# A change to a kernel

A Trainium2 kernel in Tile. Each change is traced through the code before it is run; then its result is given, and at the end why.

## The inputs

From the reference program:

~~~python
D_MODEL = 1024
BATCH = 1
SEQ = 1024
DEPTH = 2
GRID_W = 64
CTX_LEN = 256
N_MOD = 6
EPS = 1e-6
MLA_HEADS = 8
MLA_NOPE = 64
MLA_ROPE = 32
MLA_V = 64
MLA_Q_LORA = 256
MLA_KV_LORA = 128
ROPE_BASE = 10000.0
Q_BLOCK = 128
CONV_CH = 256
CONV_K = 31
HY_CH = 256
HY_ORDER = 2
HY_SHORT_K = 3
HY_EMB = 33
HY_BANDS = 16
HY_HID = 64
HY_DECAY_SLOW = 3.07
HY_DECAY_FAST = 15.35
MLA_OUT = MLA_HEADS * MLA_V
MIX_WIDTH = MLA_OUT + CONV_CH + HY_CH
OFF_KV = MLA_Q_LORA
OFF_CONV = OFF_KV + MLA_KV_LORA + MLA_ROPE
OFF_HY = OFF_CONV + 2 * CONV_CH
IN_COLS = OFF_HY + (HY_ORDER + 1) * HY_CH
N_EXPERTS = 16
EXPERT_FF = 1024
CAPACITY_FACTOR = 2
kernel_name = 'hybrid_mla_conformer_hyena_ec_block'
~~~

The reference program's inputs, by name, type and shape:

~~~text
x: float32 [1, 1024, 1024]
c: float32 [1, 1024]
ctx: float32 [1, 256, 1024]
c_ctx: float32 [1024]
mod_w: float32 [2, 1024, 6144]
mod_b: float32 [2, 6144]
norm1_g: float32 [2, 1024]
w_in: float32 [2, 1024, 1696]
q_a_g: float32 [2, 256]
w_q_b: float32 [2, 256, 768]
kv_a_g: float32 [2, 128]
w_kv_b: float32 [2, 128, 1024]
conv_dw_w: float32 [2, 31, 256]
conv_dw_b: float32 [2, 256]
conv_ln_g: float32 [2, 256]
conv_ln_b: float32 [2, 256]
hy_short_w: float32 [2, 3, 768]
hy_short_b: float32 [2, 768]
hy_w1: float32 [2, 33, 64]
hy_b1: float32 [2, 64]
hy_w2: float32 [2, 64, 64]
hy_b2: float32 [2, 64]
hy_w3: float32 [2, 64, 1024]
hy_sin_freq: float32 [2, 2, 64]
hy_decay: float32 [2, 256]
hy_skip: float32 [2, 2, 256]
group_norm_g: float32 [2, 1024]
w_out: float32 [2, 1024, 1024]
norm2_g: float32 [2, 1024]
router_w: float32 [2, 1024, 16]
w_gate: float32 [2, 16, 1024, 1024]
w_up: float32 [2, 16, 1024, 1024]
w_down: float32 [2, 16, 1024, 1024]
final_norm_g: float32 [1024]
~~~

## The kernel

This version passes the check below. Parts that the changes do not touch are left out, as marked.

~~~python
import math
from contextlib import ExitStack
from types import SimpleNamespace
import numpy as np
import concourse.bass as bass
import concourse.tile as tile
from concourse import bacc as _bacc
from concourse import mybir
from concourse.bass_utils import run_bass_kernel_spmd as _run
from concourse.masks import make_identity
F32 = mybir.dt.float32
F32R = mybir.dt.float32r
U32 = mybir.dt.uint32
AF = mybir.ActivationFunctionType
ALU = mybir.AluOpType
AX = mybir.AxisListType
# ... lines 17 to 22 stand in the diff
def _bc(ap, n):
    return bass.AP(tensor=ap.tensor, offset=ap.offset, ap=[[0, n]] + [list(x) for x in ap.ap])
def lap(parts):
    before = iter(())
    for part in parts:
        for late in part:
            yield
            if next(before, None):
                yield
            if late:
                break
        for _ in before:
            yield
        before = part
    for _ in before:
        yield
class Kernel:
    def __init__(self, nc, tc, A, out, es, dbg=None):
        self.nc, self.tc, self.A, self.out, self.dbg = nc, tc, A, out, dbg or {}
        self.T, self.S, self.V, self.G = nc.tensor, nc.scalar, nc.vector, nc.gpsimd
        self.pp = None
        self.dp = es.enter_context(tc.tile_pool(name="dram", bufs=1, space=bass.MemoryType.DRAM))
        self.cp = es.enter_context(tc.tile_pool(name="const", bufs=1))
        self.n = 0
    def pool(self, es, name, bufs=2):
        return es.enter_context(self.tc.tile_pool(name=name, bufs=bufs, reuse_waits="tile"))
    def banks(self, es, **tags):
        assert sum(tags.values()) <= 8
        self.n += 1
        pool = es.enter_context(self.tc.tile_pool(name=f"psum{self.n}", bufs=1, space=bass.MemoryType.PSUM, reuse_waits="tile"))
        def ps(tag, shape=(128, 512)):
            self.n += 1
            return pool.tile(list(shape), F32, name=f"{tag}{self.n}", tag=tag, bufs=tags[tag])
        return ps
    def t(self, pool, shape, dt, tag, bufs=None):
        self.n += 1
        return pool.tile(list(shape), dt, name=f"{tag}_{self.n}", tag=tag, bufs=bufs)
# ... lines 60 to 62 left out
    def hilo(self, hi, lo, src, eng=None):
        self.S.activation(hi, src, AF.Copy)
        (eng or self.V).tensor_tensor(lo, src, hi.bitcast(F32), ALU.subtract)
    def mm3(self, out, ah, al, bh, bl, first, last):
        mm = self.T.matmul
        mm(out, ah, bh, start=first, stop=False, skip_group_check=True)
        mm(out, ah, bl, start=False, stop=False, skip_group_check=True)
        mm(out, al, bh, start=False, stop=last, skip_group_check=True)
    def mm(self, out, a, b, first=True, last=True):
        self.T.matmul(out, a, b, start=first, stop=last, skip_group_check=True)
    def rsqrt(self, out, ss):
        n = out.shape[-1]
        self.G.tensor_scalar(out, ss, EPS, None, ALU.add)
        self.G.tensor_tensor(out, out, self.mhalf[: out.shape[0], :n], ALU.pow)
    def consts(self):
        nc, A, cp = self.nc, self.A, self.cp
# ... lines 79 to 82 left out
        self.ones = self.t(cp, [128, 64], F32, "ones")
        self.V.memset(self.ones, 1.0)
# ... lines 85 to 94 left out
        self.modd = [self.t(d, [6, 2, 1024], F32, f"modd{l}") for l in range(2)]
# ... lines 96 to 98 left out
        self.yd = [[self.t(d, [n, 128, 1280], F32, f"yd{l}{n}") for n in (3, 1, 4)] for l in range(2)]
        self.xd = [self.t(d, [1280 - 256 * l, 1024], F32, f"xd{l}") for l in range(2)]
        self.hd = [self.t(d, [1280 - 256 * l, 1024], F32, f"hd{l}") for l in range(2)]
    def mod(self, l, P, ps):
        nc, A, V = self.nc, self.A, self.V
        w_ = A["mod_w"][l].rearrange("(p k) n -> p k n", k=8)
        for v in range(0, 6, 2):
            acc = ps("macc")
# ... lines 107 to 110 left out
            for j in range(4):
                c = v * 1024 + 512 * j
                nc.scalar.dma_start(b[32 * j:32 * j + 2, :], _bc(A["mod_b"][l, c:c + 512], 2))
                vv, h = v + j // 2, 512 * (j % 2)
                if vv in (1, 4):
                    nc.scalar.dma_start(g[32 * j:32 * j + 2, :], _bc(A["norm1_g" if vv == 1 else "norm2_g"][l, h:h + 512], 2))
            for k in range(8):
                w = self.t(P, [128, 2048], F32, "mw", bufs=3)
                nc.sync.dma_start(w, w_[:, k, v * 1024:v * 1024 + 2048])
                for j in range(4):
                    self.mm(acc[32 * j:32 * j + 32, :], self.cT[:, k, :], w[:, 512 * j:512 * j + 512], k == 0, k == 7)
                yield
            V.tensor_tensor(b, acc, b, ALU.add)
            if v in (0, 4):
                r = slice(64, 128) if v == 0 else slice(0, 64)
                V.scalar_tensor_tensor(b[r], b[r], 1.0, g[r], ALU.add, ALU.mult)
            for j in range(4):
                nc.sync.dma_start(self.modd[l][v + j // 2][:, 512 * (j % 2):512 * (j % 2) + 512], b[32 * j:32 * j + 2, :])
            yield
        self.dump(f"mod{l}", self.modd[l])
    def sin(self, P, out, x, n):
        V = self.V
# ... lines 133 to 137 left out
        c2 = float(_r12(np.float64(2 * math.pi - c1)))
        c3 = 2 * math.pi - c1 - c2
        V.scalar_tensor_tensor(x, k, -c1, x, ALU.mult, ALU.add)
        V.scalar_tensor_tensor(x, k, -c2, x, ALU.mult, ALU.add)
# ... lines 142 to 144 left out
    def filter_taps(self, l, F, P, ps):
        nc, A, S, V, G = self.nc, self.A, self.S, self.V, self.G
# ... lines 147 to 167 left out
        wk = (w1, w2)
        chunks = [(c, min(512, npos - c)) for c in range(0, npos, 512)]
        for k in range(2):
            K = 33 if k == 0 else 64
# ... lines 172 to 184 left out
        for i in range(nts):
# ... lines 186 to 196 left out
            sq = self.t(P, [128, 2, 2, 256], F32, "sq", bufs=2)
# ... lines 198 to 208 left out
    def spectra(self, F, P, ps, jobs, lo_t, nk, units, mats, er_, n, nrm_i):
        nc, A, S, V, G = self.nc, self.A, self.S, self.V, self.G
# ... lines 211 to 230 left out
        for nm, s_, op in (("pe", "p", ALU.add), ("po", "p", ALU.subtract), ("qo", "q", ALU.subtract), ("qe", "q", ALU.add)):
# ... lines 232 to 247 left out
            for un, ex, m, kind, unit in units:
                if un != nm:
                    continue
                W = self.t(P, [128, 2, nk, 128], F32R, "fw", bufs=2)
# ... lines 252 to 267 left out
    def filters(self):
        A = self.A
        with ExitStack() as es:
            M = self.pool(es, "mod", 2)
# ... lines 272 to 300 left out
    def win(self, l, M):
        nc, A, S, V, G = self.nc, self.A, self.S, self.V, self.G
        last = l == 1
        with ExitStack() as es:
            H = self.pool(es, f"hT{l}", 1)
            hh = self.t(H, [128, 8, 1280], F32R, "hTh")
            hl = self.t(H, [128, 8, 1280], F32R, "hTl")
# ... lines 308 to 310 left out
            with ExitStack() as es2:
                P = self.pool(es2, f"qkv{l}", 2)
                ps = self.banks(es2, t=2, q=4, mm=2)
                wh = self.t(P, [128, 8, 448], F32R, "wth", bufs=1)
                wl = self.t(P, [128, 8, 448], F32R, "wtl", bufs=1)
                for k in range(0, 8, 2):
                    wr = self.t(P, [128, 1024], F32, "xin", bufs=4)[:, :896].rearrange("p (k n) -> p k n", k=2)
# ... lines 318 to 323 left out
                for g0, g1 in ((0, 4), (4, 8), (8, 10)):
# ... lines 325 to 327 left out
                    for i in range(g0, g1):
# ... lines 329 to 334 left out
                        junk = self.t(P, [128, 1024], F32, "junk", bufs=1)
                        st = self.t(P, [128, 1], F32, "st", bufs=4)
# ... lines 337 to 354 left out
                    for i in range(g0, g1):
                        p = ps("mm")
# ... lines 357 to 359 left out
                        st = self.t(P, [128, 2], F32, "st2", bufs=4)
# ... lines 361 to 390 left out
            with ExitStack() as es2:
# ... lines 392 to 401 left out
                for m in range(10):
                    wr = self.t(P, [128, 8, 128], F32, "wfr")
                    nc.sync.dma_start(wr, A["w_fm"][l][m])
                    wh = self.t(P, [128, 8, 128], F32R, "wfh")
                    wl = self.t(P, [128, 8, 128], F32R, "wfl")
# ... lines 407 to 409 left out
                        p = ps("mm")
# ... lines 411 to 440 left out
        S, V, G = self.S, self.V, self.G
# ... lines 442 to 454 left out
    def conv(self, l, M, P, ps):
        nc, S, V = self.nc, self.S, self.V
        acc, w2 = M["cacc"], M["cw2"]
# ... lines 458 to 480 left out
    def mla(self, l, M):
        nc, A, S, V, G = self.nc, self.A, self.S, self.V, self.G
        last = l == 1
        with ExitStack() as es:
            P = self.pool(es, f"mla{l}", 2)
            H = self.pool(es, f"hy{l}", 1)
# ... lines 487 to 495 left out
            def fixed(i):
                K = Ks[i]
# ... lines 498 to 505 left out
            def values(i):
                wr = self.t(P, [128, 512], F32, "rd", bufs=1)[:, :256]
                wh, wl = (self.t(P, [128, 2, 128], F32R, f"wq{x}", bufs=1).rearrange("p a b -> p (a b)") for x in "hl")
# ... lines 509 to 517 left out
            def prepare(h):
                K, Q, QC = Ks[h % 2], Qs[h % 2], Cs[h % 2]
# ... lines 520 to 577 left out
    def queries(self, P, ps, l, h, M, Q, QC, tab):
        nc, A, S, V, G = self.nc, self.A, self.S, self.V, self.G
        wr = M["wq"]
        wh = self.t(P, [128, 2, 128], F32R, "wqh", bufs=1)
        wl = self.t(P, [128, 2, 128], F32R, "wql", bufs=1)
# ... lines 583 to 603 left out
    def keys(self, P, ps, l, h, M, K):
        wh, wl = M["wkhl"]
# ... lines 606 to 612 left out
        V = self.V
# ... lines 614 to 633 left out
    def attend(self, P, ps, l, lanes, Vt, kts):
        nc, S, V, G = self.nc, self.S, self.V, self.G
        N = lanes[0][4]
        tail = lanes[0][0] == lanes[1][0] == 7
        st = SimpleNamespace(o=None, sums=[None, None])
        def unit(n, kt):
            u = SimpleNamespace(kt=kt, pts=[None, None], finish=None)
            s = slice(128 * kt, 128 * kt + 128)
            def score(i):
                _, K, Q, c, _, _ = lanes[i]
# ... lines 644 to 680 left out
    def heads(self, l, h, M):
        M["wk"] = self.t(M["pool"], [128, 64], F32, "wk")
        M["wq"] = self.t(M["pool"], [128, 2, 128], F32, "wq")
        self.nc.sync.dma_start(M["wk"], self.A["w_k"][l][h])
        self.nc.sync.dma_start(M["wq"], self.A["w_q"][l][h])
    def hyena(self, l, M, P, ps):
        nc, A, S, V, G = self.nc, self.A, self.S, self.V, self.G
        last = l == 1
# ... lines 689 to 702 left out
        def product(px, gt, u, w, y):
            x = px.rearrange("p (s c) -> p s c", s=2)
            m1 = self.t(P, [128, 2, 256], F32, "m1y", bufs=1)[:, :, :w]
            m2 = self.t(P, [128, 2, 256], F32, "m2y", bufs=1)[:, :, :w]
            re = gt[:, 0:3:2, :] if u == 0 else gt[:, 0:1, :].to_broadcast([128, 2, w])
            V.tensor_tensor(m1, x, re, ALU.mult)
            V.tensor_tensor(m2, x[:, ::-1, :], gt[:, 1:2, :].to_broadcast([128, 2, w]), ALU.mult)
            G.tensor_tensor(m1[:, 0], m1[:, 0], m2[:, 0], ALU.add)
            G.tensor_tensor(m1[:, 1], m1[:, 1], m2[:, 1], ALU.subtract)
            self.hilo(y[0], y[1], m1)
# ... lines 713 to 719 left out
        def halves(o, blk):
            fw, ci, si = ((("C2", "S2"), "C2i", "S2i"), (("C4", "C4"), "C4", "C4"))[blk]
            T = self.t(P, [128, 2, 2, 2, 256], F32R, "hT", bufs=2)
# ... lines 723 to 727 left out
            for ct in range(2):
# ... lines 729 to 732 left out
                else:
                    V.tensor_tensor(small[0][:, ct], f[:, 511:255:-1], f[:, 0:256], ALU.subtract)
                    V.tensor_tensor(small[1][:, ct], g[:, 255::-1], g[:, 256:512], ALU.add)
            for i in range(2):
                p = ps("hx", (128, 2, 256))
                for b in range(2):
                    for ct in range(2):
                        self.T.transpose(p[:, b, 128 * ct:128 * ct + 128], small[i][:, ct, 128 * b:128 * b + 128], self.ident)
                split(T, p, (slice(None), i))
                yield 0
            y = []
            for j in range(2):
                g = load_g(2 * blk + j, self.gd[l], o)
                p = ps("hx")
                c = slice(128 * j, 128 * j + 128)
                for i, nm in enumerate(fw):
                    for b in range(2):
                        self.mm3(p[:, 256 * i:256 * i + 256], D[nm][0][:, b, c], D[nm][1][:, b, c], T[:, 0, b, i], T[:, 1, b, i], b == 0, b == 1)
                y.append(operands())
                product(p, g, 2 * blk + j, 256, y[j])
                yield 0
            for s, Dm in ((0, D[ci]), (1, D[si])):
                acc = ps("ha", (128, 2, 256))
                for j in range(2):
                    yh, yl = y[j]
                    for ct in range(2):
                        c = slice(128 * ct, 128 * ct + 128)
                        self.mm3(acc[:, ct], yh[:, s, c], yl[:, s, c], Dm[0][:, j, :], Dm[1][:, j, :], j == 0 and ct == 0, j == 1)
                for ct in range(2):
                    e, a = EO[:, ct, s], acc[:, ct]
                    if blk == 0:
                        S.activation(e[:, 0:256], a, AF.Copy)
                    elif s == 0:
                        V.tensor_tensor(e[:, 511:255:-1], e[:, 0:256], a, ALU.subtract)
                        V.tensor_tensor(e[:, 0:256], e[:, 0:256], a, ALU.add)
                    else:
                        V.tensor_tensor(e[:, 256:512], a, e[:, 255::-1], ALU.subtract)
                        V.tensor_tensor(e[:, 0:256], e[:, 0:256], a[:, ::-1], ALU.add)
                yield 1
        def whole(o, ct, D):
            T = self.t(P, [128, 2, 4, 2, 128], F32R, "hT", bufs=2)
            for i, src in enumerate((v[:, ct, 0:512], fe[:, ct])):
                p = ps("hx", (128, 4, 128))
                for b in range(4):
                    self.T.transpose(p[:, b, :], src[:, 128 * b:128 * b + 128], self.ident)
                split(T, p, (slice(None), i))
                yield 0
            ys = []
            for j in range(4):
                g = load_g(4 + j, self.gd[l], o, slice(128 * ct, 128 * ct + 128))
                p = ps("hx")[:, 0:256]
                c = slice(128 * j, 128 * j + 128)
                for b in range(4):
                    self.mm3(p, D[b][0][:, 0, c], D[b][1][:, 0, c], T[:, 0, b], T[:, 1, b], b == 0, b == 3)
                if j % 2 == 0:
                    y = operands()
                ys.append([x[:, :, 128 * (j % 2):128 * (j % 2) + 128] for x in y])
                product(p, g, 4 + j, 128, ys[j])
                yield 0
            e, q = EO[:, ct, 0], EO[:, ct, 1]
            for s in range(2):
                acc = ps("ha")
                for j, (yh, yl) in enumerate(ys):
                    self.mm3(acc, yh[:, s], yl[:, s], D[j][0][:, 0], D[j][1][:, 0], j == 0, j == 3)
                if s == 0:
                    V.tensor_tensor(q, q, acc, ALU.add)
                    yield 1
                else:
                    V.tensor_tensor(e, e, acc[:, ::-1], ALU.add)
            y = v[:, ct]
            V.tensor_tensor(y[:, 0:512], e, q, ALU.add)
            V.tensor_tensor(y[:, 1023:511:-1], e, q, ALU.subtract)
            for h in range(2):
                s = slice(512 * h, 512 * h + 512)
# ... lines 807 to 810 left out
        def context(o):
            T = self.t(P, [128, 2, 2, 256], F32R, "hT", bufs=2)
            da, db = table(A["k_dctx"][:, :, 0:3]), table(A["k_dctx"][:, :, 3:6])
            dc = [tuple(x[:, m % 3] for x in (da, db)[m // 3]) for m in range(6)]
            for ct in range(2):
                s = v[:, ct, 1024:1280]
                V.tensor_tensor(cx[:, 0, ct], s[:, 0:128], s[:, 255:127:-1], ALU.add)
                V.tensor_tensor(cx[:, 1, ct], s[:, 0:128], s[:, 255:127:-1], ALU.subtract)
            p = ps("hx", (128, 2, 256))
            for i in range(2):
                for ct in range(2):
                    self.T.transpose(p[:, i, 128 * ct:128 * ct + 128], cx[:, i, ct], self.ident)
            split(T, p, ())
            yield 0
            y = []
            for u, cd, sd, dc_, ds_ in ((0, 0, 1, 0, 1), (1, 2, 3, 1, 0)):
                g = load_g(u, self.gdc, o)
                p = ps("hx")
                for s, m, i in ((0, cd, dc_), (1, sd, ds_)):
                    self.mm3(p[:, 256 * s:256 * s + 256], dc[m][0], dc[m][1], T[:, 0, i], T[:, 1, i], True, True)
                y.append(operands())
                product(p, g, u, 256, y[u])
                yield 0
            pq = ps("ha")
            for u, ic, is_ in ((0, 4, 5), (1, 2, 3)):
                yh, yl = y[u]
                for ct in range(2):
                    c = slice(128 * ct, 128 * ct + 128)
                    for s, m in ((0, ic), (1, is_)):
                        a = 256 * ct + 128 * (s if u == 0 else 1 - s)
                        self.mm3(pq[:, a:a + 128], yh[:, s, c], yl[:, s, c], dc[m][0], dc[m][1], u == 0 and s == 0 and ct == 0, u == 1)
# ... lines 842 to 845 left out
            for ct in range(2):
                a = cx[:, 0, ct]
                S.activation(a, pq[:, 256 * ct + 128:256 * ct + 256], AF.Copy)
# ... lines 849 to 851 left out
                V.tensor_tensor(y[:, 255:127:-1], b, a, ALU.subtract)
                V.tensor_tensor(y, y, x[:, ct], ALU.mult)
            yield 1
        def parts(o):
            for ct in range(2):
                V.tensor_tensor(fe[:, ct], v[:, ct, 511::-1], v[:, ct, 512:1024], ALU.add)
                V.tensor_tensor(v[:, ct, 0:512], v[:, ct, 0:512], v[:, ct, 1023:511:-1], ALU.subtract)
# ... lines 859 to 862 left out
                yield whole(o, ct, D)
            if not last:
                yield context(o)
        for o in range(2):
            yield from lap(parts(o))
        for ct in range(2):
            nc.sync.dma_start(self.yd[l][2][2 + ct][:, :n], v[:, ct, :n])
    def wout(self, l, R):
# ... lines 871 to 931 stand in the diff
                    src = self.xd[0][128 * i:128 * i + 128]
# ... lines 933 to 961 stand in the diff
                        self.T.transpose(p[:, k, :], h.rearrange("p (f k) -> p k f", k=8)[:, 4 * b + k, :], self.ident)
                    S.activation(hT[:, 4 * b:4 * b + 4, :], p, AF.Copy)
                pl = ps("rt")
# ... lines 965 to 978 stand in the diff
        S, V = self.S, self.V
        ts = slice(8, 10) if s else slice(0, 8)
        lg, aff = R["lg"][:, ts, :], R["aff"][:, ts, :]
        n = lg.shape[1]
        mx = self.t(R["pool"], [128, n], F32, f"rmx{s}")
        row = lambda x: x.unsqueeze(2).to_broadcast([128, n, 16])
        V.tensor_reduce(mx, lg, AX.X, ALU.max)
        V.tensor_tensor(aff, lg, row(mx), ALU.subtract)
# ... lines 987 to 989 left out
        V.tensor_tensor(aff, aff, row(mx), ALU.mult)
    def selected(self, R, s):
        G = self.G
        ts = slice(8, 10) if s else slice(0, 8)
        aff, rhs = R["aff"][:, ts, :], R["rhs"][:, ts]
        for j in range(2):
            G.tensor_copy(rhs[:, :, :, j], self.tid[:, ts].unsqueeze(2).to_broadcast(list(aff.shape)))
        G.tensor_copy(rhs[:, :, :, 2], aff)
        G.tensor_tensor(rhs[:, :, :, 3], aff, rhs[:, :, :, 2].bitcast(F32), ALU.subtract)
    def route_ctx(self, R, ps, ar, wk):
        V = self.V
        self.affinities(R, 1)
        p = ps("rt")
        for i in range(2):
            self.T.transpose(p[0:16, 128 * i:128 * i + 128], R["aff"][:, 8 + i, :], self.ident)
        V.tensor_copy(ar, p[0:16, :256])
        m8 = self.t(R["pool"], [16, 8], F32, "m8c")
        for r in range(4):
            V.max(m8, ar if r == 0 else wk)
            V.match_replace(wk, m8, ar if r == 0 else wk, -1.0)
        V.tensor_scalar(wk, wk, -1.0, None, ALU.is_equal)
        V.tensor_tensor_scan(ar, wk, wk, 0.0, ALU.add, ALU.bypass)
        V.tensor_tensor(ar, ar, wk, ALU.mult)
        p = ps("rt")
        for i in range(2):
            self.T.transpose(p[:, 16 * i:16 * i + 16], ar[:, 128 * i:128 * i + 128], self.ident[0:16, 0:16])
        V.tensor_copy(R["slot"][:, 8:10, :].rearrange("p a b -> p (a b)"), p[:, :32])
        self.selected(R, 1)
    def route(self, R, ps, tag, P):
        V = self.V
        self.affinities(R, 0)
        flat = lambda x: x.rearrange("p a b -> p (a b)")
        t = lambda nm, n=128: self.t(P, [128, n], F32, nm, bufs=1)
        ar, wk, so, mv, a, b = (t("ro" + c) for c in "arsmxy")
        p = ps(tag)
        self.T.transpose(p[:, 0:128], flat(R["aff"][:, 0:8, :]), self.ident)
        V.tensor_copy(ar, p[:, 0:128])
        for r in range(16):
            c = slice(8 * r, 8 * r + 8)
            V.max(so[:, c], ar if r == 0 else wk)
            if r < 15:
                V.match_replace(wk, so[:, c], ar if r == 0 else wk, -1.0)
# ... lines 1032 to 1042 left out
        self.mm(p[0:16, 0:128], self.ident[0:32, 16:32], so[0:32])
# ... lines 1044 to 1047 left out
        self.mm(p[:, 0:1], R["same"][0:16, :], th[0:16, 0:1])
        V.tensor_copy(th[:, 1:2], p[:, 0:1])
        V.tensor_scalar(a, ar, th[:, 1:2], None, ALU.is_gt)
        V.tensor_scalar(b, ar, th[:, 1:2], None, ALU.is_equal)
# ... lines 1052 to 1054 left out
        self.mm(p[:, 0:1], R["same"], th[:, 2:3], True, False)
        self.mm(p[:, 0:1], R["before"], th[:, 3:4], False, True)
# ... lines 1057 to 1062 left out
        self.mm(p[:, 0:1], R["before"], th[:, 5:6])
# ... lines 1064 to 1067 left out
        self.T.transpose(p[:, 0:128], mv, self.ident)
        V.tensor_copy(flat(R["slot"][:, 0:8, :]), p[:, 0:128])
        self.selected(R, 0)
    def moe(self, l, R):
        nc, A, S, V, G = self.nc, self.A, self.S, self.V, self.G
        last = l == 1
        with ExitStack() as es:
            P = self.pool(es, f"moe{l}", 2)
            PB = self.pool(es, f"raw{l}", 1)
            PT = self.pool(es, f"top{l}", 1)
            loads = 0
            ps = self.banks(es, acc=6, dt=2) if last else self.banks(es, acc=4, dt=2, cx=2)
            g2 = self.t(P, [128, 1024], F32, "g2l", bufs=1)
            nc.sync.dma_start(g2, _bc(self.modd[l][5, 0], 128))
            if not last:
                g2c = self.t(P, [64, 512], F32, "g2c", bufs=1)
                nc.sync.dma_start(g2c[0:32, :], _bc(self.modd[l][5, 1, 0:512], 32))
                nc.sync.dma_start(g2c[32:64, :], _bc(self.modd[l][5, 1, 512:1024], 32))
            iota = self.t(P, [128, 128], F32, "iota", bufs=1)
            nc.sync.dma_start(iota, A["k_iota"])
            half = self.t(P, [64, 1], F32, "half", bufs=1)
            nc.sync.dma_start(half, A["k_half"])
# ... lines 1090 to 1096 stand in the diff
                                R["slot"][:, 0:8, e:e + 1].to_broadcast([128, 8, 128]), ALU.is_equal)
                p = ps("dt")
                for i in range(8):
                    self.mm(p[:, 0:4], oh[:, i, :], R["rhs"][:, i, e, :], i == 0, i == 7)
                idx = d["idx"] = self.t(P, [128, 1], U32, "idx", bufs=3)
                V.tensor_copy(idx, p[:, 0:1])
                gl = self.t(P, [128, 2], F32, "gl", bufs=2)
                V.tensor_copy(gl, p[:, 2:4])
                d["gate"] = self.t(P, [128, 1], F32, "gate", bufs=3)
# ... lines 1106 to 1108 left out
            def fetch_ctx(e):
                d = E[e]
                p = ps("dt")
                ohc = self.t(P, [128, 2, 64], F32R, "ohc", bufs=1)
                for q in range(2):
                    V.tensor_tensor(ohc[:, :, 32 * q:32 * q + 32], iota[:, 0:32].unsqueeze(1).to_broadcast([128, 2, 32]),
                                    R["slot"][:, 8:10, e:e + 1].to_broadcast([128, 2, 32]), ALU.is_equal)
                for i in range(2):
                    self.mm(p[0:64, 4:8], ohc[:, i, :], R["rhs"][:, 8 + i, e, :], i == 0, i == 1)
                idc = self.t(P, [64, 1], U32, "idc", bufs=2)
                V.tensor_copy(idc, p[0:64, 4:5])
                d["idc2"] = self.t(P, [64, 1], U32, "idc2", bufs=3)
                V.scalar_tensor_tensor(d["idc2"], p[0:64, 4:5], 2.0, half, ALU.mult, ALU.add)
                glc = self.t(P, [64, 2], F32, "glc", bufs=2)
                V.tensor_copy(glc, p[0:64, 6:8])
                d["gatec"] = self.t(P, [64, 1], F32, "gatec", bufs=3)
                G.tensor_tensor(d["gatec"], glc[:, 0:1], glc[:, 1:2], ALU.add)
                d["xgc"] = self.t(P, [32, 1024], F32, "xgc", bufs=1)
                G.indirect_dma_start(d["xgc"], None, self.hd[l], bass.IndirectOffsetOnAxis(ap=idc[0:32, :], axis=0))
            def tokens(e):
                d = E[e]
                xh = self.t(P, [128, 8, 128], F32R, "xh")
                xl = self.t(P, [128, 8, 128], F32R, "xl")
                for b in range(2):
                    p = ps("dt", (128, 4, 128))
                    for k in range(4):
# ... lines 1135 to 1141 stand in the diff
                d["xc"] = self.t(P, [128, 8, 32], F32, "xcT")
                p = ps("dt")
                for k in range(8):
                    self.T.transpose(p[:, 32 * k:32 * k + 32], d["xgc"].rearrange("p (f k) -> p k f", k=8)[:, k, :], self.ident[0:32, 0:32])
                S.activation(d["xc"].rearrange("p a b -> p (a b)"), p[:, 0:256], AF.Copy)
# ... lines 1147 to 1156 stand in the diff
                for kk in range(4):
                    wh = self.t(P, [128, 1024], F32R, "mwh", bufs=4 if last else 6)
                    wl = self.t(P, [128, 1024], F32R, "mwl", bufs=4 if last else 6)
                    self.hilo(wh, wl, w[:, kk, :], G if kk < early else V)
                    k = 4 * kh + kk
                    for c in range(2):
                        d = slice(512 * c, 512 * c + 512)
                        self.mm3(accs[c], x[0][:, k, :], x[1][:, k, :], wh[:, d], wl[:, d], k == 0, k == 7)
            def raw(e, m, kh):
                return E[e]["raw"][m + (2 * kh if e == 0 else 0)]
            def up(e, kh, m):
                d = E[e]
                if kh == 0:
                    d.setdefault("acc", []).append([ps("acc") for _ in range(2)])
                if e > 0:
                    if m == 0:
                        d["raw"] = []
                    d["raw"].append(weights(("w_gate", "w_up")[m], e, kh))
                product(raw(e, m, kh), kh, d["x"], d["acc"][m], (4, 2)[m] if e == 0 and kh == 0 else 0)
            def up_ctx(e, kh):
                d = E[e]
                if kh == 0:
                    d["pc"] = ps("cx")
                for kk in range(4):
                    k = 4 * kh + kk
                    for m in range(2):
                        for c in range(2):
                            r = 32 * (2 * m + c)
                            self.mm(d["pc"][r:r + 32, :], d["xc"][:, k, :], raw(e, m, kh)[:, kk, 512 * c:512 * c + 512], k == 0, k == 7)
            def hidden(e):
                d = E[e]
                h = self.t(P, [128, 1024], F32, "hff", bufs=1)
                for c in range(2):
                    s = slice(512 * c, 512 * c + 512)
                    sg = self.t(P, [128, 512], F32, "sg")
                    S.activation(sg, d["acc"][0][c], AF.Silu)
                    V.tensor_tensor(h[:, s], sg, d["acc"][1][c], ALU.mult)
                hh = self.t(P, [128, 8, 128], F32R, "hh2", bufs=1)
                hl = self.t(P, [128, 8, 128], F32R, "hl2", bufs=1)
                for b in range(2):
                    p = ps("dt", (128, 4, 128))
                    for k in range(4):
                        self.T.transpose(p[:, k, :], h.rearrange("p (f k) -> p k f", k=8)[:, 4 * b + k, :], self.ident)
                    self.hilo(hh[:, 4 * b:4 * b + 4, :], hl[:, 4 * b:4 * b + 4, :], p)
                d["h"] = (hh, hl)
            def hidden_ctx(e):
# ... lines 1203 to 1210 left out
                for k in range(8):
                    self.T.transpose(p[0:64, k, :], hc.rearrange("p (f k) -> p k f", k=8)[:, k, :], self.ident[0:64, 0:64])
                S.activation(hcT[0:64], p[0:64, :, 0:32], AF.Copy)
                S.activation(hcT[64:128], p[0:64, :, 32:64], AF.Copy)
            def down(e):
                d = E[e]
                acc = [ps("dt") for _ in range(2)]
                ws = []
                for kh in range(2):
                    w = weights("w_down", e, kh)
                    product(w, kh, d["h"], acc)
                    ws.append(w)
                y = self.t(P, [128, 1024], F32, "ymoe", bufs=1)
                for c in range(2):
                    s = slice(512 * c, 512 * c + 512)
                    V.scalar_tensor_tensor(y[:, s], acc[c], d["gate"], g2[:, s], ALU.mult, ALU.mult)
                G.indirect_dma_start(self.xd[l], bass.IndirectOffsetOnAxis(ap=d["idx"], axis=0), y, None, compute_op=ALU.add)
                if last:
                    return
                pc = ps("cx")
                for kh in range(2):
                    for kk in range(2):
                        for hf in range(2):
                            for c in range(2):
                                r = 32 * (2 * hf + c)
                                k = 4 * kh + 2 * hf + kk
                                self.mm(pc[r:r + 32, :], d["hc"][:, k, :], ws[kh][:, 2 * hf + kk, 512 * c:512 * c + 512],
                                        kh == 0 and kk == 0, kh == 1 and kk == 1)
                yc = self.t(P, [64, 512], F32, "yc", bufs=1)
                S.activation(yc, pc[64:128, :], AF.Copy)
                V.tensor_tensor(yc, pc[0:64, :], yc, ALU.add)
                V.scalar_tensor_tensor(yc, yc, d["gatec"], g2c, ALU.mult, ALU.mult)
# ... lines 1243 to 1254 stand in the diff
                if e < 15:
                    fetch(e + 1)
                if e < 16:
                    up(e, 0, 0)
                if e > 0:
                    hidden(e - 1)
                    if not last:
# ... lines 1262 to 1268 stand in the diff
                if e < 16:
                    up(e, 1, 0)
# ... lines 1271 to 1277 stand in the diff
        nc, A, S, V, G = self.nc, self.A, self.S, self.V, self.G
        with ExitStack() as es:
            P = self.pool(es, "fin", 4)
            g = self.t(P, [128, 1024], F32, "fg", bufs=1)
            nc.sync.dma_start(g, _bc(A["final_norm_g"], 128))
            for i in range(8):
                x = self.t(P, [128, 1024], F32, "fx", bufs=8)
                nc.sync.dma_start(x, self.xd[1][128 * i:128 * i + 128])
                junk = self.t(P, [128, 1024], F32, "fj")
                st = self.t(P, [128, 1], F32, "fs")
                r = self.t(P, [128, 1], F32, "fr")
                S.activation(junk, x, AF.Square, scale=1.0 / 32, accum_out=st)
                self.rsqrt(r, st)
# ... lines 1291 to 1293 left out
    def run(self, stop=None):
# ... lines 1295 to 1301 left out
        for l in range(2):
            with ExitStack() as es:
                MP = self.pool(es, f"mix{l}", 1)
                M = {"pool": MP, "kr": self.t(MP, [128, 1280], F32R, "kr"),
# ... lines 1306 to 1316 left out
            with ExitStack() as es:
                RP = self.pool(es, f"rt{l}", 1)
                R = {"pool": RP, "lg": self.t(RP, [128, 10, 16], F32, "lg"), "aff": self.t(RP, [128, 10, 16], F32, "aff"),
                     "slot": self.t(RP, [128, 10, 16], F32, "slot"), "rhs": self.t(RP, [128, 10, 16, 4], F32R, "rhs")}
                for nm in ("same", "before"):
                    R[nm] = self.t(RP, [128, 128], F32, f"rows_{nm}")
                    self.nc.sync.dma_start(R[nm], self.A["k_" + nm])
                self.wout(l, R)
                if stop == f"wo{l}":
                    return
                self.moe(l, R)
# ... lines 1328 to 1340 left out
def _constants():
# ... lines 1342 to 1351 left out
    k["k_sel2"], k["k_sel16"] = s2, s16
# ... lines 1353 to 1360 left out
    k["k_tid"] = ii(1280, dtype=np.float32).reshape(10, 128).T.copy()
# ... lines 1362 to 1365 left out
    row, col = np.repeat(ii(16, dtype=np.float32), 64), np.tile(ii(64, dtype=np.float32), 16)
    inv = np.float32(10000.0) ** (-ii(0, 16, 2, dtype=np.float32) / np.float32(16))
    ang = np.stack([row[:, None] * inv, col[:, None] * inv], axis=1).astype(np.float32)
# ... lines 1369 to 1371 left out
    tab = np.ones((128, 1024), np.float32)
    tab[64:96] = cr.T
    tab[96:128] = sr.T
# ... lines 1375 to 1377 left out
    for n in (1024, 256):
# ... lines 1379 to 1386 left out
        zs.append(z[pos].T)
        ts.append(-t[pos].reshape(n // 128, 128).T)
    k["k_zT"] = np.concatenate(zs, axis=1).copy()
    k["k_tneg"] = np.concatenate(ts, axis=1).copy()
    def filt(n, blocks, k2, plain):
# ... lines 1392 to 1397 left out
        for kk in even + odd + [k2]:
            outs.append(cosm(kk))
        alt = np.where(ii(128) % 2 == 0, 1.0, -1.0)
        for i, kk in enumerate(even + odd):
# ... lines 1402 to 1404 left out
            outs.append(m if i < plain else m * alt)
# ... lines 1406 to 1420 left out
    def dct(h):
# ... lines 1422 to 1424 left out
        c2 = np.cos(pi * (((2 * t + 1) * m) % (4 * h)) / (2 * h))
        mm = np.where(m == 0, h, m)
# ... lines 1427 to 1432 left out
    c4, s4, c2, s2, c2i, s2i = dct(256)
    for nm, m in (("C4", c4), ("C2", c2), ("S2", s2), ("C2i", c2i), ("S2i", s2i)):
        k["k_" + nm] = _mat(m)
    c4, s4, c2, s2, c2i, s2i = dct(128)
# ... lines 1437 to 1440 left out
    I = {k: np.ascontiguousarray(np.asarray(v)) for k, v in I.items()}
# ... lines 1442 to 1474 left out
    A = {n: nc.dram_tensor(f"in_{n}_dram", v.shape, mybir.dt.from_np(v.dtype), kind="ExternalInput").ap()
         for n, v in a.items()}
# ... lines 1477 to 1481 left out
~~~

## The check

Each version is built for the chip and then run in the instruction-level simulator with its race detector on. The run must end, and the outputs must be finite and agree with the reference within bounds. A version can fail by a data race, a semaphore race, a deadlock, NaN or inf, wrong values, a read of memory that it has not written, or a refusal by the build. The simulator fills memory that was never written with NaN and refuses most reads of bytes that still belong to an earlier tile. Tile gives a tile its slot at its first write; tiles of one tag take their slots in the order in which the code first writes them, while other ready work may be reordered; a deadlock over slots is found when the kernel is built.

## Change 1, to the kernel above

~~~diff
--- before.py
+++ after.py
@@ -17,6 +17,7 @@
 EPS = 1e-6
 ATT_SCALE = 96.0 ** -0.5
 NPT = 16
+NPT_RAW = 4
 SLACK, DEN = 8, 3
 WOR = 3
 PADW = 15 + 1024 + 15 + 256 + 15
@@ -871,61 +872,82 @@
         nc, A, S, V, G = self.nc, self.A, self.S, self.V, self.G
         last = l == 1
         nt = 8 if last else 10
+        W = 128 if last else 256
         with ExitStack() as es:
-            PR = self.pool(es, f"worows{l}", 1)
             PO = self.pool(es, f"woo{l}", 1)
-            P = self.pool(es, f"wo{l}", 2)
-            PJ = PR if last else P
-            ps = self.banks(es, st=1, rt=1, tp=2, mm=4)
-            rows = {}
-            for s in range(1 if last else 2):
-                for v in (2, 4, 3):
-                    r = self.t(PR, [128, 1024], F32, f"row{v}_{s}", bufs=1)
-                    nc.gpsimd.dma_start(r, _bc(self.modd[l][v, s], 128))
-                    rows[v, s] = r
-            if last:
-                junk, h = self.t(PJ, [128, 1024], F32, "wjunk", bufs=1), self.t(PJ, [128, 1024], F32, "h2", bufs=2)
+            P = self.pool(es, f"woy{l}", 2)
+            PW = self.pool(es, f"wow{l}", 1) if last else None
+            PX = self.pool(es, f"wox{l}", 2)
+            PW = PW or self.pool(es, f"wow{l}", 1)
+            ps = self.banks(es, tp=1, mm=5, rt=1, st=1)
             gn = self.t(PO, [128, 8], F32, "gn", bufs=1)
             nc.sync.dma_start(gn, A["gn_cols"][l])
             rw = self.t(PO, [128, 8, 32], F32, "rw", bufs=1)
-            V.memset(rw, 0.0)
-            nc.sync.dma_start(rw[:, :, 0:16], A["router_w"][l].rearrange("(p k) e -> p k e", k=8))
             sel16 = self.t(PO, [128, 16], F32, "sel16", bufs=1)
-            nc.sync.dma_start(sel16, A["k_sel16"])
             wh, wl = [None] * 8, [None] * 8
-            for k in (4, 5, 6, 7, 0, 1, 2, 3):
-                wr = self.t(PO, [128, 1024], F32, "wor", bufs=3 - l)
-                nc.sync.dma_start(wr, A["w_o"][l][:, k, :])
-                wh[k], wl[k] = (self.t(PO, [128, 1024], F32R, f"wo{x}{k}", bufs=1) for x in "hl")
-                S.activation(wh[k], wr, AF.Copy, scale=gn[:, k:k + 1])
-                V.scalar_tensor_tensor(wl[k], wr, gn[:, k:k + 1], wh[k].bitcast(F32), ALU.mult, ALU.subtract)
-            for i in list(range(8, nt)) + list(range(8)):
+            def row():
+                return self.t(PO, [128, 1024], F32, "xres", bufs=3)
+            def weights(ks, pool):
+                for k in ks:
+                    wr = row()
+                    nc.sync.dma_start(wr, A["w_o"][l][:, k, :])
+                    wh[k], wl[k] = (self.t(pool, [128, 1024], F32R, f"wo{x}{k}", bufs=1) for x in "hl")
+                    S.activation(wh[k], wr, AF.Copy, scale=gn[:, k:k + 1])
+                    V.scalar_tensor_tensor(wl[k], wr, gn[:, k:k + 1], wh[k].bitcast(F32), ALU.mult, ALU.subtract)
+            groups = ((0, 4, 512), (4, 6, 256), (6, 8, 256))
+            Y, T = {}, {}
+            def source(n):
+                y = self.t(P, [128, 8, W], F32, "yin", bufs=2)
+                yh, yl = (self.t(P, [128, 8, W], F32R, nm) for nm in ("yhh", "yll"))
+                for j, a, b in ((2, 4, 8), (0, 0, 3), (1, 3, 4)):
+                    q = G if j == 1 and n == 0 else nc.sync
+                    q.dma_start(y[:, a:b], self.yd[l][j].rearrange("k p t -> p k t")[:, :, n:n + W])
+                    self.hilo(yh[:, a:b], yl[:, a:b], y[:, a:b])
+                sq3 = self.t(P, [128, 4, W], F32, "ysq3", bufs=1)
+                sq = self.t(P, [128, 4, W], F32, "ysq", bufs=1)
+                S.activation(sq, y[:, 4:8], AF.Square)
+                G.tensor_tensor(sq3[:, 1:3], sq[:, 0:4:2], sq[:, 1:4:2], ALU.add)
+                sq = self.t(P, [128, 4, W], F32, "ysq", bufs=1)
+                S.activation(sq, y[:, 0:4], AF.Square)
+                G.tensor_tensor(sq3[:, 0:4:3], sq[:, 0:2], sq[:, 2:4], ALU.add)
+                G.tensor_tensor(sq3[:, 0], sq3[:, 0], sq3[:, 3], ALU.add)
+                return yh, yl, sq3
+            def scales(sq3, c, gs):
+                n = len(gs)
+                p = ps("st")
+                st, r = (self.t(P, [128, n], F32, f"{x}{n}") for x in ("st", "rst"))
+                for j, g in enumerate(gs):
+                    self.mm(p[:, j:j + 1], sq3[:, g, c:c + 128], self.ones[:, 0:1])
+                V.tensor_scalar(st, p[:, 0:n], 1.0 / groups[gs[0]][2], None, ALU.mult)
+                self.rsqrt(r, st)
+                return r
+            def product(y, g, c, d):
+                a, b, _ = groups[g]
+                p = ps("mm")
+                yh, yl, _ = y
+                for k in range(a, b):
+                    self.mm3(p, yh[:, k, c:c + 128], yl[:, k, c:c + 128], wh[k][:, d], wl[k][:, d], k == a, k == b - 1)
+                return p
+            def channels(i):
+                n = 128 * i
+                if n % W == 0:
+                    Y[n] = Y.get(n) or source(n)
+                c = n % W
+                y = Y[n - c]
+                r = scales(y[2], c, (1, 2))
+                t = self.t(PX, [128, 1024], F32, "wt1")
+                for c2 in range(2):
+                    d = slice(512 * c2, 512 * c2 + 512)
+                    pg = [product(y, g, c, d) for g in (1, 2)]
+                    S.activation(t[:, d], pg[0], AF.Copy, scale=r[:, 0:1])
+                    V.scalar_tensor_tensor(t[:, d], pg[1], r[:, 1:2], t[:, d], ALU.mult, ALU.add)
+                T[i] = t
+            def heads(i):
                 s = int(i >= 8)
-                if i % 2 == 0:
-                    y = self.t(P, [128, 8, 256], F32, "yin", bufs=2 - l)
-                    yh, yl = (self.t(P, [128, 8, 256], F32R, nm) for nm in ("yhh", "yll"))
-                    for j, a, b in ((2, 4, 8), (0, 0, 3), (1, 3, 4)):
-                        nc.sync.dma_start(y[:, a:b], self.yd[l][j].rearrange("k p t -> p k t")[:, :, 128 * i:128 * i + 256])
-                        self.hilo(yh[:, a:b], yl[:, a:b], y[:, a:b])
-                    sq3 = self.t(P, [128, 4, 256], F32, "ysq3", bufs=1)
-                    sq = self.t(P, [128, 4, 256], F32, "ysq", bufs=1)
-                    S.activation(sq, y[:, 4:8], AF.Square)
-                    G.tensor_tensor(sq3[:, 1:3], sq[:, 0:4:2], sq[:, 1:4:2], ALU.add)
-                    sq = self.t(P, [128, 4, 256], F32, "ysq", bufs=1)
-                    S.activation(sq, y[:, 0:4], AF.Square)
-                    G.tensor_tensor(sq3[:, 0:4:3], sq[:, 0:2], sq[:, 2:4], ALU.add)
-                    G.tensor_tensor(sq3[:, 0], sq3[:, 0], sq3[:, 3], ALU.add)
-                c = 128 * (i % 2)
-                pst = ps("st")
-                groups = ((0, 4, 512), (4, 6, 256), (6, 8, 256))
-                st = self.t(P, [128, 3], F32, "st3")
-                for g in range(3):
-                    self.mm(pst[:, g:g + 1], sq3[:, g, c:c + 128], self.ones[:, 0:1])
-                for g, (a, b, w) in enumerate(groups):
-                    V.tensor_scalar(st[:, g:g + 1], pst[:, g:g + 1], 1.0 / w, None, ALU.mult)
-                r = self.t(P, [128, 3], F32, "rst3")
-                self.rsqrt(r, st)
-                x = self.t(P, [128, 1024], F32, "xres", bufs=2)
+                c = 128 * i % W
+                t, y = T[i], Y[128 * i - c]
+                r = scales(y[2], c, (0,))
+                x = row()
                 if l == 0:
                     src = A["x"][128 * i:128 * i + 128] if not s else A["ctx"][128 * (i - 8):128 * (i - 8) + 128]
                 else:
@@ -933,29 +955,20 @@
                 nc.sync.dma_start(x, src)
                 for c2 in range(2):
                     d = slice(512 * c2, 512 * c2 + 512)
-                    pg = []
-                    for a, b, _ in (groups[1], groups[2], groups[0]):
-                        p = ps("mm")
-                        for k in range(a, b):
-                            self.mm3(p, yh[:, k, c:c + 128], yl[:, k, c:c + 128], wh[k][:, d], wl[k][:, d], k == a, k == b - 1)
-                        pg.append(p)
-                    t1 = self.t(P, [128, 512], F32, "wt1")
-                    S.activation(t1, pg[0], AF.Copy, scale=r[:, 1:2])
-                    V.scalar_tensor_tensor(t1, pg[1], r[:, 2:3], t1, ALU.mult, ALU.add)
-                    V.scalar_tensor_tensor(t1, pg[2], r[:, 0:1], t1, ALU.mult, ALU.add)
-                    V.tensor_tensor(t1, t1, rows[2, s][:, d], ALU.mult)
-                    V.tensor_tensor(x[:, d], t1, x[:, d], ALU.add)
+                    p = product(y, 0, c, d)
+                    V.scalar_tensor_tensor(t[:, d], p, r, t[:, d], ALU.mult, ALU.add)
+                    V.tensor_tensor(t[:, d], t[:, d], rows[2, s][:, d], ALU.mult)
+                    V.tensor_tensor(x[:, d], t[:, d], x[:, d], ALU.add)
                 nc.sync.dma_start(self.xd[l][128 * i:128 * i + 128], x)
-                junk = self.t(PJ, [128, 1024], F32, "wjunk", bufs=1)
+                h = self.t(PX, [128, 1024], F32, "h2", bufs=2 - l)
                 s1 = self.t(P, [128, 1], F32, "s1")
                 r1 = self.t(P, [128, 1], F32, "r1")
-                S.activation(junk, x, AF.Square, scale=1.0 / 32, accum_out=s1)
+                S.activation(h, x, AF.Square, scale=1.0 / 32, accum_out=s1)
                 self.rsqrt(r1, s1)
-                h = self.t(PJ, [128, 1024], F32, "h2", bufs=2)
                 V.scalar_tensor_tensor(h, x, r1, rows[4, s], ALU.mult, ALU.mult)
                 V.tensor_tensor(h, h, rows[3, s], ALU.add)
                 nc.sync.dma_start(self.hd[l][128 * i:128 * i + 128], h)
-                hT = self.t(P, [128, 8, 128], F32, "h2T")
+                hT = self.t(PX, [128, 8, 128], F32, "h2T", bufs=2 - l)
                 for b in range(2):
                     p = ps("tp", (128, 4, 128))
                     for k in range(4):
@@ -965,14 +978,34 @@
                 for k in range(8):
                     j = k % 4
                     self.mm(pl[32 * j:32 * j + 32, 0:128], rw[:, k, :], hT[:, k, :], k < 4, k >= 4)
-                lp = self.t(P, [128, 128], F32, "lpart")
+                lp = self.t(PX, [128, 128], F32, "lpart")
                 V.tensor_copy(lp, pl[:, 0:128])
                 pl2 = ps("rt")
                 self.mm(pl2[:, 0:16], lp, sel16)
                 V.tensor_copy(R["lg"][:, i, :], pl2[:, 0:16])
-                if i == 9:
-                    ar, wk = (self.t(P, [16, 256], F32, n, bufs=1) for n in ("arc", "wkc"))
-                    self.route_ctx(R, ps, ar, wk)
+            Y[0] = source(0)
+            weights((4, 5, 6, 7), PW)
+            channels(0)
+            channels(1)
+            weights((0, 1, 2, 3), PX)
+            rows = {}
+            for s in range(1 if last else 2):
+                for v in (2, 4, 3):
+                    r = self.t(PX, [128, 1024], F32, f"row{v}_{s}", bufs=1)
+                    nc.gpsimd.dma_start(r, _bc(self.modd[l][v, s], 128))
+                    rows[v, s] = r
+            G.memset(rw, 0.0)
+            nc.sync.dma_start(rw[:, :, 0:16], A["router_w"][l].rearrange("(p k) e -> p k e", k=8))
+            nc.sync.dma_start(sel16, A["k_sel16"])
+            for i in range(nt):
+                heads(i)
+                if i == 7:
+                    self.route(R, ps, "st", PX)
+                if i + 2 < nt:
+                    channels(i + 2)
+            if not last:
+                ar, wk = (self.t(PX, [16, 256], F32, n, bufs=1) for n in ("arc", "wkc"))
+                self.route_ctx(R, ps, ar, wk)
         self.dump(f"xm{l}", self.xd[l])
         self.dump(f"h2{l}", self.hd[l])
     def affinities(self, R, s):
@@ -1090,7 +1123,7 @@
             E = [dict() for _ in range(16)]
             def fetch(e):
                 d = E[e]
-                if not last and e > 0:
+                if not last:
                     fetch_ctx(e)
                 oh = self.t(P, [128, 8, 128], F32R, "oh", bufs=1)
                 V.tensor_tensor(oh, iota.unsqueeze(1).to_broadcast([128, 8, 128]),
@@ -1135,7 +1168,7 @@
                         self.T.transpose(p[:, k, :], d["xg"].rearrange("p (f k) -> p k f", k=8)[:, 4 * b + k, :], self.ident)
                     self.hilo(xh[:, 4 * b:4 * b + 4, :], xl[:, 4 * b:4 * b + 4, :], p)
                 d["x"] = (xh, xl)
-                if not last and e > 0:
+                if not last:
                     tokens_ctx(e)
             def tokens_ctx(e):
                 d = E[e]
@@ -1147,10 +1180,10 @@
             def weights(nm, e, kh):
                 nonlocal loads
                 loads += 1
-                if last and loads % 8 in (1, 2):
-                    w = self.t(PT, [128, 4, 1024], F32, "raw", bufs=2)
+                if last and (loads - 1) % 7 < NPT_RAW:
+                    w = self.t(PT, [128, 4, 1024], F32, "raw", bufs=NPT_RAW)
                 else:
-                    w = self.t(PB, [128, 4, 1024], F32, "raw", bufs=5 if last else 4)
+                    w = self.t(PB, [128, 4, 1024], F32, "raw", bufs=7 - NPT_RAW if last else 4)
                 nc.sync.dma_start(w, A[nm][l, e].rearrange("(p k) n -> p k n", k=8)[:, 4 * kh:4 * kh + 4, :])
                 return w
             def product(w, kh, x, accs, early=0):
@@ -1243,12 +1276,6 @@
                 G.indirect_dma_start(self.xd[l].rearrange("t (h f) -> (t h) f", h=2),
                                      bass.IndirectOffsetOnAxis(ap=d["idc2"], axis=0), yc, None, compute_op=ALU.add)
             E[0]["raw"] = [weights(nm, 0, kh) for kh in range(2) for nm in ("w_gate", "w_up")]
-            if not last:
-                fetch_ctx(0)
-                tokens_ctx(0)
-                up_ctx(0, 0)
-                up_ctx(0, 1)
-            self.route(R, ps, "acc", P)
             fetch(0)
             tokens(0)
             for e in range(17):
@@ -1262,7 +1289,7 @@
                         hidden_ctx(e - 1)
                 if e < 16:
                     up(e, 0, 1)
-                    if not last and e > 0:
+                    if not last:
                         up_ctx(e, 0)
                 if e > 0:
                     down(e - 1)
@@ -1271,7 +1298,7 @@
                     if e < 15:
                         tokens(e + 1)
                     up(e, 1, 1)
-                    if not last and e > 0:
+                    if not last:
                         up_ctx(e, 1)
         self.dump(f"xo{l}", self.xd[l])
     def final(self):
~~~

### Trace

1. Hunks in order.
 - Constants: `NPT_RAW = 4` is added.
 - `wout`: new pools PO, P, PX, PW. PSUM tags become `tp=1, mm=5, rt=1, st=1`. The per-tile loop is split into `source`, `scales`, `product`, `channels` and `heads`. Tag `xres` (3 bufs) now serves raw weights and residual rows. Width `W` is 256 for layer 0 and 128 for the last layer.
 - `wout`, tile tail: `h` takes the Square output, `wjunk` goes, and `h2`, `h2T`, `lpart` move to PX.
 - `wout`, driver: one source, weights, two `channels`, then `heads(i)` followed by `channels(i + 2)`. `route` moves here on tag `st`, and `route_ctx` goes to the end.
 - `moe`: the `e > 0` guards on the context calls go, the up-front context calls go, and the `raw` slots are split 4 and 3 on the last layer.

2. PSUM count. 1+5+1+1 = 8, which meets `assert sum(tags.values()) <= 8`. Each tile is at most 512 fp32 columns, one 2 KiB bank. In `scales`, `p[:, j:j + 1]` has its own start flag for each column and one matmul per column, so clearing the written-bits loses no partial sum: nothing accumulates there.

3. Space, layer 0, bytes per partition of the printed tags.
 - PO: 12288 + 1024 + 96 = 13408.
 - P: yin 16384, yhh and yll 32768, ysq3 4096, ysq 4096, plus small ones, about 57.7 K.
 - PX: wt1, h2 and h2T at 8192 each, lpart 1024, six rows 24576, weights 32768, route about 3072, arc and wkc 2048, about 88.1 K.
 - PW: 32768.
 - The sum is about 192.0 K. The old printed pools come to about 197 K by the same method, so the need falls and the build has no new reason to refuse for space.

4. Tag `wt1`: are two slots enough? `channels(0)` takes slot 0 and `channels(1)` slot 1. `heads(0)` reads T[0] for the last time, then `channels(2)` takes slot 0. At i = 7, T[9] exists only after T[7]'s slot frees. The tag advances without a cycle.

5. Tags `yin`, `yhh`, `yll`, two slots each, W = 256. Y[0] comes up front. Y[256] is made in `channels(2)`, after `heads(0)`. Y[512] is made in `channels(4)`, after `heads(2)`, when Y[0] was last read by `heads(1)`. These close.

6. Tag `ysq3`: `sq3 = self.t(P, [128, 4, W], F32, "ysq3", bufs=1)`. It has one slot, yet `source` returns `yh, yl, sq3`, and the tuple is kept in Y for later use. Who reads it last? `channels` calls `scales(y[2], c, (1, 2))`, and `heads` calls `scales(y[2], c, (0,))`, which reads `sq3[:, 0, c:c + 128]`. For Y[0] in layer 0 the readers are channels(0), channels(1), heads(0) and heads(1). So the slot is not free before the matmul of heads(1).

7. Trips of layer 0 by hand. The driver runs `heads(0)`, then `channels(2)`: n = 256, 256 % 256 = 0, so `source(256)` runs. Its first write of the new tile is `G.tensor_tensor(sq3[:, 1:3], ...)`. That write needs the one `ysq3` slot, which waits on the group-0 matmul of `heads(1)`, a call that the code makes only after `channels(2)`.
 Can heads(1) be scheduled ahead of that write? Its matmul writes `p = ps("st")`. Tag `st` has one bank, and its tiles are first written in code order: channels(0), channels(1), heads(0), channels(2), heads(1). The `st` tile of channels(2) is first written by `self.mm(p[:, j:j + 1], sq3[:, g, c:c + 128], ...)`, which reads the sq3 of source(256).

8. The chain closed up:
 - sq3 of Y[256] needs the slot held by sq3 of Y[0].
 - That slot frees after the `st` matmul of heads(1).
 - That matmul's `st` tile must follow the `st` tile of channels(2).
 - That tile's first write reads sq3 of Y[256].
 This is a cycle with no exit. Reordering other ready work does not break it, since both links are slot order and data. In the old loop all three groups of both halves were read before the next pair's sq3 was written, so one slot sufficed there.

9. The last layer checks the same way, even earlier. With W = 128, `channels(1)` has n = 128 and runs `source(128)` while `heads(0)` still has to read group 0 of Y[0]. The `st` order is channels(0), channels(1), heads(0): the same cycle. It is reached only if layer 0 is passed.

10. Remaining places, briefly.
 - `rows`, `rw` and `sel16` are written in the driver before the first `heads` call, and `row()` needs no preset.
 - `G.memset(rw, 0.0)` and the load of `rw[:, :, 0:16]` overlap; Tile orders the two writes.
 - `route` at i = 7 reads `R["lg"][:, 0:8]`, all eight written by then.
 - `S.activation(h, ...)` then V's write of `h` is a write after a write on one tile, tracked by Tile.
 - `moe`, last layer: `(loads - 1) % 7 < NPT_RAW` gives 4 slots in PT and 3 in PB, 7 in all as before.
 - `up_ctx(0, kh)` reads `raw(0, m, kh)`, index m + 2·kh, which matches the list built as kh outer, m inner.

11. Weighing. The only fault found is the slot cycle of `ysq3` against `st`. It does not depend on timing, as both orders are fixed by the code, and it is met at layer 0's channels(2), while the kernel is being built. No data race, space or operand fault comes before it on the printed lines. The forecast is that the build finds a deadlock over slots.

Verdict before the run: it deadlocks (chance of passing: 4 in 100).

### Result

The version deadlocked.

~~~text
DeadlockException: Deadlock detected!
Tile yin_2038_8909 (needed by I-8912, InstDMACopy from kernel.py::904) is waiting for a slot of tag 'yin' of pool 'woy0' (bufs=2); all of that tag's slots are held by yin_1934_8393, yin_1986_8651.
Tile ysq_1939_8409 (needed by I-8410, InstActivation from kernel.py::911) is waiting for a slot of tag 'ysq' of pool 'woy0' (bufs=1); all of that tag's slots are held by ysq_1938_8406.
Tile ysq3_1937_8405 (needed by I-8408, InstTensorTensor from kernel.py::909) is waiting for a slot of tag 'ysq3' of pool 'woy0' (bufs=1); all of that tag's slots are held by ysq3_1870_8162.
Tile yhh_1987_8652 (needed by I-8655, InstActivation from kernel.py::65) is waiting for a slot of tag 'yhh' of pool 'woy0' (bufs=2); all of that tag's slots are held by yhh_1868_8151, yhh_1935_8394.
Tile xres_2026_8838 (needed by I-8839, InstDMACopy from kernel.py::955) is waiting for a slot of tag 'xres' of pool 'woo0' (bufs=3); all of that tag's slots are held by xres_1951_8461, xres_1974_8580, xres_2003_8719.
Tile mm1953_8479 (needed by I-8480, InstMatmult from kernel.py::69) is waiting for a slot of tag 'mm' of pool 'psum1863' (bufs=5); all of that tag's slots are held by mm1944_8422, mm1945_8429, mm1946_8438, mm1947_8445, mm1952_8463.
If the tiles on a line above must be live at the same time, raise bufs= for their tag or give some of them another tag.
  line 1505, in kernel: with tile.TileContext(nc, schedule_with_timeline_sim=True) as tc, ExitStack() as es:
~~~

## Trying a fix

Steps 6 to 8 found it. The message's ysq3_1937_8405, first written at line 909, waits for the single slot of pool woy0 held by ysq3_1870_8162. A repair must keep two source tuples live, so ysq3 needs the two slots that yhh and yll already have.

~~~diff
--- before.py
+++ after.py
@@ -904,5 +904,5 @@
                     q.dma_start(y[:, a:b], self.yd[l][j].rearrange("k p t -> p k t")[:, :, n:n + W])
                     self.hilo(yh[:, a:b], yl[:, a:b], y[:, a:b])
-                sq3 = self.t(P, [128, 4, W], F32, "ysq3", bufs=1)
+                sq3 = self.t(P, [128, 4, W], F32, "ysq3", bufs=2)
                 sq = self.t(P, [128, 4, W], F32, "ysq", bufs=1)
                 S.activation(sq, y[:, 4:8], AF.Square)
~~~

Source(256) can write its sums while heads(1) still reads Y[0]; Y[512] comes only after heads(1), and the last layer keeps two tuples too, so two slots suffice. The other waits follow from the first. The cost is 4096 bytes per partition in layer 0: about 195.7 thousand against 196.7 thousand for the old printed tags. Remaining risks are left-out tiles of route and its use of the single st bank. A pass is likely. Chance of passing: 83 in 100.

The patched version passed the check.

The run confirms that two `ysq3` slots end the deadlock and that the extra 4096 bytes per partition of layer 0 fit; the patched version was not run on a chip. The patch cures the fault for the check: the split stays whole, no order is added, and only the space is given up. The single `st` bank also serves `route` without a deadlock. The try says that `ysq3` needs two slots, which is stricter than the code asks: taking the group-0 scale in `channels` with the other two would also let the slot go before the next `source` call, if the scale were kept for `heads`. The space totals in the forecast leave out the part of `route` that is not printed.

## Why change 1 failed

The deciding rule is that tiles of one tag are first written in code order, and that a slot frees only after the last reader of its tile; the exercise states the order. The old loop protected these lines because it read all three groups of both halves of a pair before the next pair's `sq3` was written. The message names no `st` tile, so that link is likely, read from the code.

On a chip. The build stops while the instructions are being ordered, so no program exists and nothing reaches a chip.

The trace in hindsight. The forecast was right, and steps 6 to 8 decided it. Recounted, PO takes 13408 bytes and PX 88064, about 192.0 K in all against about 197 K before, leaving out the part of `route` that is not printed. Step 10 on `route` rests partly on left-out lines. The last-layer cycle of step 9 was not reached by the failing run; the patched version gives it the same way out. The pass of the patched version agrees with steps 4 and 5 on `wt1` and `yin`, and with step 10 on the `raw` split.

To carry over. When one loop body is split so that its parts run in different trips, recount for each tag how many of its tiles are live until the last reader, and check whether that reader waits, through data or through the code order of any tag, on a tile that needs the slot.
